# A change to a kernel

A Trainium2 kernel in raw Bass. Each change is traced through the code before it is run; then its result is given, and at the end why.

## The inputs

From the reference program:

~~~python
D_MODEL = 1024
BATCH = 1
SEQ = 1024
DEPTH = 1
DEC_BATCH = 8
DEC_SEQ = 1
PAST_LEN = 8192
PAGE_SIZE = 128
EPS = 1e-6
D_S5 = D_MODEL // 2
S5_GROUP_CH = 16
S5_GROUPS = D_S5 // S5_GROUP_CH
S5_STATE = 64
D_LRU = D_MODEL // 2
LRU_HEADS = 8
LRU_BW = D_LRU // LRU_HEADS
CONV_W = 4
LRU_C = 8.0
PEER_HEADS = 8
PEER_DQ = 256
PEER_DK = PEER_DQ // 2
N_KEYS = 128
N_EXPERTS = N_KEYS * N_KEYS
PEER_TOPK = 16
PEER_BLOCK = 128
D_IN = D_S5 + 2 * D_LRU + 2 * D_MODEL
SPLITS = (D_S5, D_S5 + D_LRU, D_S5 + 2 * D_LRU, D_S5 + 2 * D_LRU + D_MODEL)
kernel_name = "hybrid_s5_rglru_peer_step"
~~~

The reference program's inputs, by name, type and shape:

~~~text
x_prompt: float32 [1, 1024, 1024]
x_sample: float32 [8, 1, 1024]
state_s5_re: float32 [1, 8, 32, 64]
state_s5_im: float32 [1, 8, 32, 64]
state_lru_h: float32 [1, 8, 512]
state_conv: float32 [1, 8, 3, 512]
w_in: float32 [1, 1024, 3584]
s5_lam_re: float32 [1, 32, 64]
s5_lam_im: float32 [1, 32, 64]
s5_log_dt: float32 [1, 32]
s5_b_re: float32 [1, 32, 64, 16]
s5_b_im: float32 [1, 32, 64, 16]
s5_c_re: float32 [1, 32, 16, 64]
s5_c_im: float32 [1, 32, 16, 64]
s5_d: float32 [1, 512]
s5_w_glu: float32 [1, 512, 512]
s5_b_glu: float32 [1, 512]
conv_w: float32 [1, 4, 512]
conv_b: float32 [1, 512]
lru_w_a: float32 [1, 8, 64, 64]
lru_b_a: float32 [1, 8, 64]
lru_w_x: float32 [1, 8, 64, 64]
lru_b_x: float32 [1, 8, 64]
lru_lam: float32 [1, 8, 64]
w_proj_a: float32 [1, 512, 1024]
w_proj_b: float32 [1, 512, 1024]
w_out: float32 [1, 1024, 1024]
norm_mix: float32 [1, 1024]
norm_ffn: float32 [1, 1024]
peer_w_q: float32 [1, 1024, 2048]
peer_keys: float32 [1, 8, 2, 128, 128]
peer_u: float32 [1, 16384, 1024]
peer_v: float32 [1, 16384, 1024]
norm_final: float32 [1024]
~~~

## The kernel

This version passes the check below. Parts that the changes do not touch are left out, as marked.

~~~python
from contextlib import ExitStack
import numpy as np
import concourse.bass as bass
from concourse import mybir
F32 = mybir.dt.float32
U32 = mybir.dt.uint32
I32 = mybir.dt.int32
ALU = mybir.AluOpType
ACT = mybir.ActivationFunctionType
AX = mybir.AxisListType.X
P = 128
D = 1024
KT = D // P
SEQ = 1024
NS = 8
TOK = SEQ + NS
TILES = SEQ // P
C = 256
CH = SEQ // C
N = C + NS
SEG = 64
EPS = 1e-6
DB = 512
QT = DB // P
SJ = 16
CONV = 4
HEADS = 8
TOPK = 16
NKEY = 128
RING = 4
SLOTS = 28 + 4 + 8 + 8 + 16
NEG = -3.0e38
CONSTS = 10
PAIR = 2
BT = HEADS * TOPK // PAIR
BC = 2 * BT
BH = TOPK // PAIR
OWN = 4 * BH
OLD = BC - OWN
SLOT = 2 * HEADS * TOPK
UV = 8
PE4, DVE4 = 3, 1
SB_AT = 104
SA = PAIR * (SB_AT + 1)
U_XL, U_U, U_YL, U_GATE, U_GA, U_GB, U_GLU, U_MIX, U_OUT, U_Q, UNITS = 0, 4, 8, 12, 20, 28, 36, 40, 48, 56, 72
EVACS = 56
AT_GATE, AT_S5, AT_LRU, AT_Y, AT_GLU, AT_MIX, AT_OUT, AT_X2, AT_TR, AT_PROJ, AT_Q = \
    14, 17, 23, 25, 50, 53, 62, 71, 74, 75, 81
SECOND_AT = 10
def at_in(u):
    return 5 * u // 4
def at_ga(m):
    return 16 + 2 * m
def at_s5(jp):
    return AT_S5 + 4 * jp
def at_y(q):
    return AT_Y + 8 * q
def at_gate(q):
    return AT_GATE + q // 2
def at_lru(q):
    return AT_LRU + 8 * q
def at_mix(m):
    return AT_MIX + m
def at_out(k):
    return AT_OUT + 9 * k // 8
def at_proj(h, s):
    return AT_PROJ + 6 * h + 2 * s
def at_scores(h):
    return AT_PROJ + 6 * h + 4
def at_q(h):
    return AT_Q + 6 * h
def final_stage(c, s, prev):
    if BT <= s < BT + 5:
        return c, 0, s - BT
    if s >= BC:
        return c, 1, s - BC
    if s < 5 and prev is not None:
        return prev, 1, s
    return c, 0, None
def on_dve(i):
    return i % 4 == 3
def pe_slots(i):
    return PE4 * (i // 4) + min(i % 4, PE4)
def dve_slots(i):
    return DVE4 * (i // 4)
def slot_unit(l):
    return l if l < 12 else l + 8
def columns(c):
    return C if isinstance(c, int) and c < CH - 1 else N
def need(engine, semaphore, value):
    if not isinstance(value, int) or value > 0:
        engine.wait_ge(semaphore, value)
def interleaved(steps, done):
    def upto(t):
        while done[0] < t:
            next(steps)
            done[0] += 1
    return upto
def spread(batches, c, cp):
    if cp is not None:
        yield from batches(cp, OWN, BC, None)
    yield from batches(c, 0, OWN, cp)
def paced(batches, c, cp):
    return interleaved(spread(batches, c, cp), [OLD if cp is None else 0])
class Arena:
    def __init__(self, tensor, at=0):
        self.tensor, self.at = tensor, at
    def take(self, *dims, dt=F32):
        n = int(np.prod(dims))
        v = self.tensor[:, self.at:self.at + n]
        self.at += n
        if dt != F32:
            v = v.bitcast(dt)
        if len(dims) == 2:
            v = v.rearrange("p (a b) -> p a b", a=dims[0])
        elif len(dims) == 3:
            v = v.rearrange("p (a b c) -> p a b c", a=dims[0], b=dims[1])
        return v
def build(nc, i_, o_):
    with ExitStack() as ctx:
        ARENA = 53100
        arena = ctx.enter_context(nc.sbuf_tensor("arena", [P, ARENA], F32))
        psum = ctx.enter_context(nc.psum_tensor("psum", [P, 8, 512], F32))
        hn_dram = nc.dram_tensor("hn_scratch", (NS, D), F32, kind="Internal").ap()
        s8_dram = nc.dram_tensor("s8_scratch", (NS, HEADS, 2 * NKEY), F32, kind="Internal").ap()
        idx_dram = nc.dram_tensor("idx_scratch", (NS, TOPK, HEADS), U32, kind="Internal").ap()
        g_dram = nc.dram_tensor("g_scratch", (NS, TOPK, HEADS), F32, kind="Internal").ap()
        def sem(name):
            return ctx.enter_context(nc.semaphore(name))
        T = Arena(arena)
# ... lines 131 to 190 left out
        S = Arena(arena, s5_at)
# ... lines 192 to 195 left out
        TA, TB = SEG // 8, 8
        NT = TA + TB + 1
# ... lines 198 to 203 left out
        W = Arena(arena, T.at)
# ... lines 205 to 210 left out
        HJ = SJ // 2
        big, big2 = W.take(HJ, SEG), W.take(HJ, SEG)
        assert W.at <= T.at + UV * 2 * D
        R = Arena(arena, T.at)
        uvring = R.take(UV, 2 * D)
        hn = [R.take(D) for _ in range(2)]
        acc = [R.take(D) for _ in range(2)]
        dg = R.take(2 * PAIR, P)
        idxn = R.take(2 * HEADS, TOPK, dt=U32)
        gn = R.take(2 * HEADS, TOPK)
        dots_ = R.take(4, PAIR)
        ac = R.take(4, PAIR)
        wt = R.take(4, PAIR)
        ss2, rt2 = R.take(1), R.take(1)
        i8 = R.take(TOPK, dt=U32)
# ... lines 226 to 235 left out
        K = Arena(arena, s5_at)
# ... lines 237 to 286 left out
        st_out = sem("st_out")
        pool_at = sem("pool_at")
        dve_at = sem("dve_at")
        act_at = sem("act_at")
        sp_at = sem("sp_at")
        uv_in = [sem(f"uv_in{k}") for k in range(UV)]
        u_used = sem("u_used")
        v_pe = sem("v_pe")
        v_dve = sem("v_dve")
        w_ok, dg_ok = sem("w_ok"), sem("dg_ok")
        second_ok = sem("second_ok")
# ... lines 298 to 308 left out
        PB = [psum[:, 0, :], psum[:, 1, :]]
        SB = [psum[:, 2, :], psum[:, 3, :]]
        YB = [psum[:, 4, :], psum[:, 5, :]]
        OUTB = [PB, YB, SB]
        MIXB = [SB, YB]
        PV = psum[:, 6:8, :]
        PVf = PV.rearrange("p a b -> p (a b)")
        PS = psum[:, 4:6, :]
# ... lines 317 to 319 left out
        def flat(v):
            return v.rearrange("p a b -> p (a b)")
        def halves(v):
            return v.rearrange("p (r n) -> p r n", r=2)
        def parities(v):
            return v.rearrange("p (n r) -> p r n", r=2)
        def rows_of(last):
            return [(0, P, 0), (1, P, P)] + ([(2, NS, C)] if last else [])
        block = ctx.enter_context(nc.Block())
        @block.sync
        def _(sp):
# ... lines 331 to 334 left out
            def load_weights(l):
                width = weights[l].shape[1]
                sp.dma_start(ring[:, l % RING, 0:width], weights[l]).then_inc(slot_in[l % RING], 16)
# ... lines 338 to 345 left out
            def wait(semaphore, value):
                sp.wait_ge(semaphore, value)
                sp.sem_inc(sp_at, 1)
            def load_x(c, last):
                wait(lru_ok, QT * (c + 1))
                if not (isinstance(c, int) and c == 0):
                    wait(y_out[0], 16 * c)
                sp.dma_start(acc[0], i_["x_tok"][bass.ds(c * C, P), :]).then_inc(tok_in, 16)
                sp.dma_start(x_tok[:, 0], i_["x_tok"][bass.ds(c * C + P, P), :]).then_inc(tok_in, 16)
                if last:
                    sp.dma_start(x_tok[0:NS, 1], i_["x_tok"][SEQ:TOK, :]).then_inc(tok_in, 16)
            def chunk(c, last):
                for l in range(RING, SLOTS):
                    if l == 52:
                        wait(x2_ok, 4 * (c + 1) + (2 if last else 0))
                        if last:
                            sp.dma_start(nfs, i_["norm_final"].partition_broadcast(P)).then_inc(nfs_in, 16)
                            wait(hn_ok, 2 * CH + 1)
                            sp.dma_start(hn_dram, hns[0:NS]).then_inc(hns_out, 16)
                        else:
                            n = columns(c + 1)
                            sp.dma_start(hT[:, :, 0:n], i_["xT"][:, :, bass.ds((c + 1) * C, n)]).then_inc(x_in, 16)
                    if l == 48:
                        sp.wait_ge(mix_ok, KT * (c + 1))
                        sp.dma_start(nffn, i_["norm_ffn"].partition_broadcast(P)).then_inc(nf_in, 16)
                    if l >= 48 and l % 2 == 0:
                        h = (l - 48) // 2
                        need(sp, s_mm, HEADS * c + h - 1)
                        sp.dma_start(kb[:, h % 2], i_["keys"][:, 2 * h:2 * h + 2, :]).then_inc(key_in[h % 2], 16)
                    sp.wait_ge(unit, UNITS * c + slot_unit(l - RING) + 1)
                    load_weights(l)
                    if l == 40:
                        load_x(c, last)
                if not last:
                    for l in range(RING):
                        sp.wait_ge(unit, UNITS * c + slot_unit(SLOTS - RING + l) + 1)
                        load_weights(l)
            chunk(0, False)
            with sp.Fori(0, CH - 2) as cp:
                chunk(cp + 1, False)
            chunk(CH - 1, True)
            sp.dma_start(o_["s5_s"], hS).then_inc(st_out, 16)
# ... lines 388 to 401 left out
            sp.wait_ge(hns_out, 16)
            sp.wait_ge(yo_ok, 2 * CH - 1)
            for t in range(NS):
                sp.dma_start(hn[0][16 * t:16 * t + 16], hn_dram[t].partition_broadcast(16)).then_inc(hnS_in, 16)
            sp.wait_ge(yos_ok, 1)
            sp.dma_start(o_["y_sample"], x_tok[0:NS, 1]).then_inc(ys_out, 16)
            sp.wait_ge(ys_out, 16)
            for t in range(2):
                sp.wait_ge(y_out[t], 16 * CH)
            sp.wait_ge(st_out, 16 * 7)
        @block.gpsimd
        def _(pool):
            pool.memset(ident, 0.0).then_inc(cz, 1)
            pool.memset(ones, 1.0).then_inc(const_ok, 1)
            pool.memset(xl[:, :, 0:CONV - 1], 0.0).then_inc(halo_ok, 1)
            pool.wait_ge(cz, 1)
            pool.affine_select(out=ident, in_=ident, compare_op=ALU.not_equal, fill=1.0, base=0,
                               pattern=[[-1, P]], channel_multiplier=1).then_inc(const_ok, 1)
            pool.memset(bp[0], 0.0).then_inc(const_ok, 1)
            pool.memset(bp[1], 0.0).then_inc(const_ok, 1)
            pool.memset(kT, 0.0).then_inc(const_ok, 1)
            for out, pattern, base, mult in ((tau[:, 0:TA], [[2 * TB, TA]], 0, 0), (tau[:, TA:TA + TB], [[2, TB]], 2, 0),
                                             (tau[:, TA + TB:NT], [[1, 1]], 1, 0),
                                             (iota, [[1, 16]], 0, 0), (mk, [[-16, NS]], 0, 1)):
                pool.iota(out, pattern, base=base, channel_multiplier=mult,
                          allow_small_or_imprecise_dtypes=True).then_inc(const_ok, 1)
            def gather(r, column):
                pool.indirect_dma_start(uvring[:, r], None, i_["uv"],
                                        bass.IndirectOffsetOnAxis(column, 0)).then_inc(uv_in[r], 16)
            def gathers(c, first, last):
                for i in range(first, last):
                    if i < SLOT // 2 and i % TOPK == 0:
                        pool.wait_ge(idx_ok, HEADS * c + i // TOPK + 1)
                        pool.sem_inc(pool_at, 1)
                    if on_dve(i):
                        pool.wait_ge(v_dve, dve_slots(SLOT) * c + dve_slots(i) + 1)
                    else:
                        pool.wait_ge(v_pe, pe_slots(SLOT) * c + pe_slots(i) + 1)
                    pool.sem_inc(pool_at, 1)
                    gather(i % UV, flat(idxn)[:, i:i + 1])
            with pool.Fori(0, CH - 1) as c:
                gathers(c, 0, SLOT)
            c = CH - 1
            gathers(c, 0, SA)
            pool.wait_ge(sc_in, 32)
            pool.sem_inc(pool_at, 1)
            for h in range(HEADS):
                i = SA + h
                if on_dve(i):
                    pool.wait_ge(v_dve, dve_slots(SLOT) * c + dve_slots(i) + 1)
                else:
                    pool.wait_ge(v_pe, pe_slots(SLOT) * c + pe_slots(i) + 1)
                pool.sem_inc(pool_at, 1)
                gather(i % UV, iS[:, h:h + 1])
            for h in range(HEADS):
                pool.wait_ge(vs_pe, h + 1)
                pool.sem_inc(pool_at, 1)
                gather((SA + h) % UV, flat(idxn)[:, SA + h:SA + h + 1])
            gathers(c, SA + HEADS, SLOT)
        @block.scalar
        def _(act):
            def af(out, in_, f, **kw):
                return nc.scalar.activation(out, in_, f, **kw)
            def norm_squares(c, n):
                act.wait_ge(x_in, 16 * (c + 1))
                need(act, hn_ok, 2 * c)
                af(ga[:, :, 0:n], hT[:, :, 0:n], ACT.Square).then_inc(sq_ok, 1)
            def norm_root(c, n):
                act.wait_ge(ms_ok, c + 1)
                af(rstd[:, 0:n], rstd[:, 0:n], ACT.Sqrt).then_inc(rt_ok, 1)
            def weigh(c, b):
                r = b % 4
                act.wait_ge(u_used, SLOT * c + PAIR * (b + 1))
                af(ac[:, r], dots_[:, r], ACT.Gelu_apprx_tanh)
                act.drain()
                for k in range(PAIR):
                    i = PAIR * b + k
                    ins = af(wt[:, r, k:k + 1], ac[:, r, k:k + 1], ACT.Copy, scale=flat(gn)[:, i:i + 1])
                if on_dve(i):
                    ins.then_inc(w_ok, 1)
                act.drain()
                act.wait_ge(v_pe, pe_slots(SLOT) * c + pe_slots(PAIR * (b - 1)) + 2 * PE4)
                for k in range(PAIR):
                    if not on_dve(PAIR * b + k):
                        ins = af(dg[:, PAIR * (b % 2) + k], ident, ACT.Copy, scale=wt[:, r, k:k + 1])
                ins.then_inc(dg_ok, 1)
            def batches(c, lo, hi, prev):
                for s in range(lo, hi):
                    fc, t, stage = final_stage(c, s, prev)
                    if stage == 0:
                        act.dma_start(hn[t], i_["norm_final"].partition_broadcast(P)).then_inc(fin_in[t], 16)
                    elif stage == 1:
                        act.wait_ge(add_ok, 2 * fc + t + 1)
                        af(PVf, acc[t], ACT.Square, accum_out=ss2).then_inc(sum_ok, 1)
                    elif stage == 2:
                        act.wait_ge(fm_ok, 2 * fc + t + 1)
                        af(rt2, ss2, ACT.Sqrt).then_inc(fr_ok, 1)
                    elif stage == 4:
                        act.wait_ge(yo_ok, 2 * fc + t + 1)
                        act.sem_inc(act_at, 1)
                        act.dma_start(o_["y_prompt"][bass.ds(fc * C + t * P, P), :], acc[t]).then_inc(y_out[t], 16)
                    if s == SECOND_AT:
                        if prev is not None:
                            act.wait_ge(y_out[1], 16 * c)
                            act.wait_ge(yo_ok, 2 * c)
                        af(acc[1], x_tok[:, 0], ACT.Copy)
                        af(hn[1], hn1, ACT.Copy).then_inc(second_ok, 1)
                    if s < BC:
                        weigh(c, s)
                    yield
            def sample():
                act.wait_ge(sc_in, 32)
                for h in range(0, HEADS, PAIR):
                    act.wait_ge(us_used, h + PAIR)
                    af(acS[:, h:h + PAIR], accS[:, h:h + PAIR], ACT.Gelu_apprx_tanh)
                    act.drain()
                    for k in range(PAIR):
                        af(wS[:, h + k:h + k + 1], acS[:, h + k:h + k + 1], ACT.Copy, scale=gS[:, h + k:h + k + 1])
                    act.drain()
                    for k in range(PAIR):
                        af(w8[:, h + k], mk2, ACT.Copy, scale=wS[:, h + k:h + k + 1]).then_inc(w8_ok, 1)
            def sample_squares():
                act.wait_ge(adds_ok, 1)
                af(PSf[0:NS], x_tok[0:NS, 1], ACT.Square, accum_out=ss[0:NS, 0:1]).then_inc(sums_ok, 1)
            def sample_root():
                act.wait_ge(fms_ok, 1)
                af(ss[0:NS, 1:2], ss[0:NS, 0:1], ACT.Sqrt).then_inc(frs_ok, 1)
            def z(c, q, last, upto):
                upto(at_y(q))
                act.wait_ge(y_mm, SJ // 2 * c + 2 * q + 2)
                if q == 0:
                    need(act, second_ok, c)
                ins = af(parities(yS[:, q, 0:C]), halves(YB[q % 2][:, 0:C]), ACT.Gelu_apprx_tanh)
                if last:
                    ins = af(yS[:, q, C:N], YB[q % 2][:, C:N], ACT.Gelu_apprx_tanh)
                ins.then_inc(z_ok, 1)
            def soft(n, rows, tiles):
                act.wait_ge(cs_ok, n + 1)
                for t in range(tiles):
                    ins = af(en[0:rows, t], esh[0:rows, t], ACT.Exp, accum_out=esum[0:rows, t:t + 1])
                ins.then_inc(exp_ok, 1)
            def chunk(c, cp, last):
                n = N if last else C
                first = cp is None
                upto = paced(batches, c, cp)
# ... lines 547 to 587 left out
                for m in range(2 * KT):
# ... lines 589 to 598 left out
                    act.wait_ge(unit, UNITS * c + U_GA + m + 1)
                    dst = (ga if m < KT else gb)[:, m % KT, 0:n]
                    af(dst, PB[m % 2][:, 0:n], ACT.Sigmoid).then_inc(evac, 1)
                z(c, QT - 1, last, upto)
# ... lines 603 to 608 left out
                for t, rn, r0 in rows_of(last):
# ... lines 610 to 612 left out
                    act.drain()
                act.sem_inc(sq2_ok, 1)
                upto(AT_X2 + 1)
                act.wait_ge(ms2_ok, c + 1)
# ... lines 617 to 619 left out
                act.drain()
                act.sem_inc(rt2_ok, 1)
                upto(AT_TR)
                act.wait_ge(tr_ok, c + 1)
# ... lines 624 to 627 left out
                act.drain()
                act.sem_inc(tr_ev, 1)
                for h in range(HEADS):
                    for s in range(2):
                        upto(at_proj(h, s))
                        act.wait_ge(unit, UNITS * c + U_Q + 2 * h + s + 1)
                        af(qT[:, s, 0:n], PB[s][:, 0:n], ACT.Copy).then_inc(evac, 1)
                        if h == 2 and not last:
                            if s == 0:
                                norm_squares(c + 1, columns(c + 1))
                            else:
                                norm_root(c + 1, columns(c + 1))
                    if h:
# ... lines 641 to 649 left out
                    act.drain()
                    act.sem_inc(s_ev, 1)
                    if last:
                        act.dma_start(s8_dram[:, h, :], flat(sS8[0:NS])).then_inc(s8_out, 16)
                upto(at_q(HEADS - 1) + 3)
                soft(HEADS * c + HEADS - 1, P, 2)
                upto(BC)
                if last:
                    act.wait_ge(s8_out, 16 * HEADS)
                    act.dma_start(flat(sS[0:NS * HEADS, 0:2]), s8_dram.rearrange("t h k -> (t h) k")).then_inc(s8_in, 16)
                    soft(HEADS * CH, NS * HEADS, 1)
            act.sem_inc(sum_ok, 1)
            norm_squares(0, C)
            norm_root(0, C)
            act.wait_ge(const_ok, CONSTS)
            chunk(0, None, False)
            with act.Fori(0, CH - 2) as cp:
                chunk(cp + 1, cp, False)
            chunk(CH - 1, CH - 2, True)
            for s, _ in enumerate(batches(CH - 1, OWN, BC + 5, None), OWN):
                if s == SB_AT:
                    sample()
                elif s == SB_AT + 3:
                    sample_squares()
                elif s == SB_AT + 4:
                    sample_root()
        @block.vector
        def _(dve):
            V = nc.vector
            def tt(out, a, b, op):
                return V.tensor_tensor(out, a, b, op)
            def ts(out, a, s1, s2=None, op0=ALU.mult, op1=ALU.add):
                if s2 is None:
                    return V.tensor_scalar(out, a, s1, None, op0)
                return V.tensor_scalar(out, a, s1, s2, op0, op1)
            def stt(out, a, s1, b, op0=ALU.mult, op1=ALU.add):
                return V.scalar_tensor_tensor(out=out, in0=a, scalar=s1, in1=b, op0=op0, op1=op1)
            def chain(*steps):
                for f in steps:
                    f()
                    dve.drain()
            def norm_mean(c, n):
                dve.wait_ge(ss_ok, c + 1)
                ts(rstd[:, 0:n], SB[0][:, 0:n], 1.0 / D, EPS).then_inc(ms_ok, 1)
            def norm_scale(c, n):
                dve.wait_ge(rt_ok, c + 1)
                V.reciprocal(rstd[:, 0:n], rstd[:, 0:n])
                dve.drain()
                for k in range(KT):
                    stt(hT[:, k, 0:n], hT[:, k, 0:n], nmix[:, k:k + 1], rstd[:, 0:n], ALU.mult, ALU.mult).then_inc(hT_ok, 1)
            dve.memset(carr, 0.0)
            dve.memset(lcar, 0.0)
            dve.wait_ge(par_in, 16 * 12)
            norm_mean(0, C)
            norm_scale(0, C)
            dve.wait_ge(const_ok, CONSTS)
            ts(mk2, mk, 0.0, None, ALU.is_ge)
            dve.drain()
            ts(mk, mk, 16.0, None, ALU.is_lt)
            dve.drain()
            tt(mk2, mk2, mk, ALU.mult)
            dve.drain()
            dve.sem_inc(v_dve, 2 * DVE4)
            LN2H, LN2L = 0.693359375, -2.12194440e-4
            MAGIC = 12582912.0
            chain(
                lambda: ts(e0, ldt, -87.0, 88.0, ALU.max, ALU.min),
                lambda: ts(e1, e0, 1.4426950408889634, MAGIC, ALU.mult, ALU.add),
                lambda: ts(e1, e1, MAGIC, None, ALU.subtract),
                lambda: V.scalar_tensor_tensor(out=e2, in0=e1, scalar=-LN2H, in1=e0, op0=ALU.mult, op1=ALU.add),
                lambda: V.scalar_tensor_tensor(out=e2, in0=e1, scalar=-LN2L, in1=e2, op0=ALU.mult, op1=ALU.add),
                lambda: ts(e3, e2, 1.0 / 5040, 1.0 / 720),
            )
            for coef in (1.0 / 120, 1.0 / 24, 1.0 / 6, 0.5, 1.0, 1.0):
                chain(lambda: tt(e3, e3, e2, ALU.mult), lambda: ts(e3, e3, 1.0, coef))
            chain(
                lambda: ts(e1, e1, 127.0, 8388608.0, ALU.add, ALU.mult),
                lambda: V.tensor_copy(ei, e1),
                lambda: tt(e5, e3, ei.bitcast(F32), ALU.mult),
                lambda: tt(th, lim, e5, ALU.mult),
                lambda: tt(e0, lre, e5, ALU.mult),
                lambda: ts(e0, e0, -0.5),
            )
            zl = [ztmp[:, :, k] for k in range(6)]
            chain(
                lambda: ts(zl[2], lam, -1.0),
                lambda: tt(zl[3], lam, zl[2], ALU.min),
                lambda: V.tensor_copy(zl[0], zl[3]),
                lambda: ts(zl[5], zl[2], 0.0, None, ALU.max),
            )
            dve.sem_inc(set_a, 1)
            def bt3(a):
                return a.unsqueeze(2).to_broadcast([P, SJ, NT])
# ... lines 743 to 745 left out
            chain(
# ... lines 747 to 761 left out
                lambda: tt(q1, q1, q2, ALU.add),
                lambda: ts(q0, q0, -3.1415925, 3.1415925, ALU.max, ALU.min),
                lambda: ts(q1, q1, -3.1415925, 3.1415925, ALU.max, ALU.min),
            )
            dve.sem_inc(set_a, 1)
            dve.wait_ge(set_b, 1)
            chain(
# ... lines 769 to 814 left out
            def over(a, n):
                return a.unsqueeze(2).to_broadcast([P, SJ, n])
            ts(craw[:, 1], craw[:, 1], -1.0)
            for dst, fr, fi in ((bp[0], gre, gim), (bp[1], fre, fim)):
                for part, (x, y, op) in enumerate(((0, 1, ALU.subtract), (1, 0, ALU.add))):
# ... lines 820 to 825 left out
                    dve.drain()
            dve.sem_inc(bp_ok, 1)
            for half in range(SJ // HJ):
                js = slice(HJ * half, HJ * half + HJ)
                def small(part, axis, js=js):
                    v = sc[:, part, js, 0:TA] if axis == 0 else sc[:, part, js, TA:TA + TB]
                    return v.unsqueeze(3 if axis == 0 else 2).to_broadcast([P, HJ, TA, TB])
                b4 = [x.rearrange("p j (a b) -> p j a b", a=TA) for x in (big, big2)]
                for dst, (p0, p1), (p2, p3), op in ((cosT, (1, 1), (0, 0), ALU.subtract),
# ... lines 835 to 840 left out
            def c_tables():
# ... lines 842 to 851 left out
                dve.drain()
                dve.sem_inc(s5_ok, 1)
            def sample_states():
                w0, w1 = [flat(v)[:, 0:SJ * NS].rearrange("p (a b) -> p a b", b=NS) for v in (rc, rs)]
# ... lines 856 to 861 left out
                for q in range(QT):
                    for k in range(CONV - 1):
                        if k == 0:
                            ts(cSmp[:, q], sconv[:, q, 0], convw[:, q:q + 1], convb[:, q:q + 1])
                        else:
                            stt(cSmp[:, q], sconv[:, q, k], convw[:, 4 * k + q:4 * k + q + 1], cSmp[:, q])
                        dve.drain()
            def conv(c, q, last):
                n = N if last else C
                dve.wait_ge(evac, EVACS * c + U_XL + q + 1)
                ts(xc[:, q, 0:C], xl[:, q, 0:C], convw[:, q:q + 1], convb[:, q:q + 1])
                dve.drain()
                for k in range(1, CONV):
                    w = convw[:, 4 * k + q:4 * k + q + 1] if k < CONV - 1 else convw3[:, q:q + 1]
                    stt(xc[:, q, 0:C], xl[:, q, k:k + C], w, xc[:, q, 0:C])
                    dve.drain()
                if last:
                    stt(xc[:, q, C:N], xl[:, q, 3 + C:3 + N], convw3[:, q:q + 1], cSmp[:, q])
                    dve.drain()
                dve.sem_inc(conv_ok, 1)
            def s5(c, jp):
                js = slice(2 * jp, 2 * jp + 2)
# ... lines 884 to 897 left out
                def scan(k, part, jj, start):
                    j = 2 * jp + jj
                    v = by2[2][:, jj, part, k]
                    V.tensor_tensor_scan(v, mag2[:, j:j + 1].to_broadcast([P, SEG]), v, start, ALU.mult, ALU.add)
# ... lines 902 to 926 left out
                dve.drain()
                dve.sem_inc(h_ok, 1)
            def lru(c, q, last):
                n = N if last else C
                if q == 0:
                    dve.wait_ge(tanh_ok, c + 1)
# ... lines 933 to 953 left out
                dve.drain()
                dve.sem_inc(lru_ok, 1)
            def topk(n, rows, tiles, weights, experts):
                K2 = 2 * tiles
                src, M, O = sS[0:rows, 0:K2], sM[0:rows, 0:K2], oh[0:rows, 0:K2]
                SV, SI, IA = sv[0:rows, 0:K2], si[0:rows, 0:K2], iab[0:rows, 0:K2]
                X1, X2, CT, PO = cd[0:rows, 0:tiles], cd2[0:rows, 0:tiles], ct[0:rows, 0:tiles], pos[0:rows, 0:tiles]
                A, EN, RS = ab[0:rows, 0:tiles], en[0:rows, 0:tiles], ersum[0:rows, 0:tiles]
# ... lines 962 to 989 left out
                dve.drain()
                tt(esh[0:rows, 0:tiles], CT, CT[:, :, 0:1].to_broadcast([rows, tiles, 16]), ALU.subtract).then_inc(cs_ok, 1)
                for t in range(tiles):
                    V.max_index(PO[:, t, rest], CT[:, t, rest], X2[:, t])
                dve.drain()
                yield
                ts(A[:, :, 0], PO, 4, None, ALU.logical_shift_right)
                ts(A[:, :, 1], PO, 15, None, ALU.bitwise_and)
                dve.drain()
                O4 = O.rearrange("p k (a b) -> p k a b", a=16)
                for k in range(K2):
                    tt(O4[:, k], A[:, k // 2, k % 2].unsqueeze(2).to_broadcast([rows, 16, 16]),
                       iota[0:rows].unsqueeze(1).to_broadcast([rows, 16, 16]), ALU.is_equal)
                dve.drain()
                for k in range(K2):
                    tt(O4[:, k], O4[:, k], SI[:, k].unsqueeze(1).to_broadcast([rows, 16, 16]), ALU.mult)
                dve.drain()
                for t in range(tiles):
                    V.reduce_sum(IA[:, 2 * t:2 * t + 2], O4[:, 2 * t:2 * t + 2], AX)
                dve.wait_ge(exp_ok, n + 1)
                V.reciprocal(RS, esum[0:rows, 0:tiles])
                dve.drain()
                for t in range(tiles):
                    ts(weights(t), EN[:, t], RS[:, t:t + 1])
                    stt(experts(t), IA[:, 2 * t], float(NKEY), IA[:, 2 * t + 1])
                dve.drain()
                yield
            def add_sums(c, t):
                dve.drain()
                dve.wait_ge(v_pe, pe_slots(SLOT) * c + pe_slots(SLOT // 2) * (t + 1) + 2 * PE4)
                tt(acc[t], PVf, acc[t], ALU.add).then_inc(add_ok, 1)
            def mean_square(c, t):
                dve.wait_ge(sum_ok, 2 * c + t + 2)
                ts(ss2, ss2, 1.0 / D, EPS).then_inc(fm_ok, 1)
            def scale_y(c, t):
                dve.wait_ge(fr_ok, 2 * c + t + 1)
                V.reciprocal(rt2, rt2)
                dve.drain()
                dve.wait_ge(fin_in[t], 16 * (c + 1))
                stt(acc[t], acc[t], rt2[:, 0:1], hn[t], ALU.mult, ALU.mult).then_inc(yo_ok, 1)
            def dots(c, b):
                for k in range(PAIR):
                    i = PAIR * b + k
                    again = 1 if isinstance(c, int) and c == CH - 1 and i >= SA else 0
                    dve.wait_ge(uv_in[i % UV], 16 * (SLOT // UV * c + i // UV + 1 + again))
                    u = uvring[:, i % UV, 0:D]
                    V.tensor_tensor_reduce(out=u, in0=u, in1=hn[i // (SLOT // 2)], scale=1.0, scalar=0.0, op0=ALU.mult,
                                           op1=ALU.add, accum_out=dots_[:, b % 4, k:k + 1]).then_inc(u_used, 1)
            def row(c, b):
                i = PAIR * b + PAIR - 1
                if on_dve(i):
                    t = i // (SLOT // 2)
                    dve.drain()
                    dve.wait_ge(w_ok, dve_slots(SLOT) * c + dve_slots(i) + 1)
                    stt(acc[t], uvring[:, i % UV, D:2 * D], wt[:, b % 4, PAIR - 1:PAIR], acc[t]).then_inc(v_dve, 1)
            def batches(c, lo, hi, prev):
                for s in range(lo, hi):
                    fc, t, stage = final_stage(c, s, prev)
                    if stage == 1:
                        add_sums(fc, t)
                    elif stage == 2:
                        mean_square(fc, t)
                    elif stage == 3:
                        scale_y(fc, t)
                    if s == BT:
                        dve.wait_ge(second_ok, c + 1)
                    if s < BC:
                        dots(c, s)
                    if 0 < s <= BC:
                        row(c, s - 1)
                    elif s == 0 and prev is not None:
                        row(prev, BC - 1)
                    yield
            def sample():
                dve.wait_ge(hnS_in, 16 * NS)
                for h in range(HEADS):
                    r = (SA + h) % UV
                    dve.wait_ge(uv_in[r], 16 * (SLOT // UV * (CH - 1) + (SA + h) // UV + 1))
                    u = uvring[:, r, 0:D]
                    V.tensor_tensor_reduce(out=u, in0=u, in1=hn[0], scale=1.0, scalar=0.0, op0=ALU.mult,
                                           op1=ALU.add, accum_out=accS[:, h:h + 1]).then_inc(us_used, 1)
            def sample_sums():
                dve.wait_ge(vs_pe, HEADS)
                tt(x_tok[0:NS, 1], PSf[0:NS], x_tok[0:NS, 1], ALU.add).then_inc(adds_ok, 1)
            def sample_mean():
                dve.wait_ge(sums_ok, 1)
                ts(ss[0:NS, 0:1], ss[0:NS, 0:1], 1.0 / D, EPS).then_inc(fms_ok, 1)
            def sample_scale():
                dve.wait_ge(frs_ok, 1)
                V.reciprocal(ss[0:NS, 1:2], ss[0:NS, 1:2])
                dve.drain()
                dve.wait_ge(nfs_in, 16)
                stt(x_tok[0:NS, 1], x_tok[0:NS, 1], ss[0:NS, 1:2], nfs[0:NS], ALU.mult, ALU.mult).then_inc(yos_ok, 1)
            def chunk(c, cp, last):
                n = N if last else C
                upto = paced(batches, c, cp)
                if last:
                    sample_states()
                for q in range(QT):
                    upto(at_in(U_XL + q) + 1)
                    conv(c, q, last)
                if not last:
                    V.tensor_copy(xl[:, :, 0:3], xl[:, :, C:C + 3]).then_inc(halo_ok, 1)
                if cp is None:
# ... lines 1094 to 1117 left out
                dve.wait_ge(unit, UNITS * c + U_Q)
                dve.wait_ge(tok_in, 16 * (2 * (c + 1) + (1 if last else 0)))
                for t, rn, r0 in rows_of(last):
                    for half in range(2):
# ... lines 1122 to 1127 left out
                dve.drain()
                dve.sem_inc(ms2_ok, 1)
                upto(AT_X2 + 2)
                dve.wait_ge(rt2_ok, c + 1)
# ... lines 1132 to 1137 left out
                for h in range(HEADS):
                    upto(at_q(h))
                    dve.wait_ge(s_ev, HEADS * c + h + 1)
                    dve.sem_inc(dve_at, 1)
                    for third, _ in enumerate(topk(HEADS * c + h, P, 2, lambda t, h=h: gn[:, HEADS * t + h],
                                                   lambda t, h=h: idxn[:, HEADS * t + h])):
                        if h == 1 and not last:
                            if third == 1:
                                norm_mean(c + 1, columns(c + 1))
                            elif third == 2:
                                norm_scale(c + 1, columns(c + 1))
                        if third < 2:
                            upto(at_q(h) + 2 * third + 2)
                    dve.sem_inc(idx_ok, 1)
                upto(BC)
                if last:
                    dve.wait_ge(s8_in, 16)
                    for _ in topk(HEADS * CH, NS * HEADS, 1, lambda t: g8[0:NS * HEADS], lambda t: i8[0:NS * HEADS]):
                        pass
                    dve.sem_inc(i8_ok, 1)
            chunk(0, None, False)
            with dve.Fori(0, CH - 2) as cp:
                chunk(cp + 1, cp, False)
            chunk(CH - 1, CH - 2, True)
            for s, _ in enumerate(batches(CH - 1, OWN, BC + 5, None), OWN):
                if s == SB_AT:
                    sample()
                elif s == SB_AT + 3:
                    sample_sums()
                elif s == SB_AT + 4:
                    sample_mean()
                elif s == SB_AT + 5:
                    sample_scale()
        @block.tensor
        def _(pe):
            mm = nc.tensor.matmul
            def norm_sum(c, n):
                pe.wait_ge(sq_ok, c + 1)
                for k in range(KT):
                    ins = mm(SB[0][:, 0:n], ones, ga[:, k, 0:n], start=(k == 0), stop=(k == KT - 1))
                ins.then_inc(ss_ok, 1)
            def slot(c, l):
                pe.wait_ge(slot_in[l % RING], 16 * (SLOTS // RING * c + l // RING + 1))
                return ring[:, l % RING, :]
            def project(c, u, l, rhs, k, n):
                w = slot(c, l)
                e = u if u < U_MIX else u - 16
                if u not in (U_Q, U_Q + 1):
                    need(pe, evac, EVACS * c + e - 1)
                for t in range(k):
                    ins = mm(PB[u % 2][:, 0:n], w[:, P * t:P * t + P], rhs[:, t, 0:n], start=(t == 0), stop=(t == k - 1))
                ins.then_inc(unit, 1)
            def s5_in(c, j):
                o, q, jp = 32 * (j % 4), j // 4, j // 2
                if j % 2 == 0 and jp >= 1:
                    pe.wait_ge(bu_read, SJ // 2 * c + jp)
                pe.wait_ge(evac, EVACS * c + U_U + q + 1)
                for part in range(2):
                    for r in range(2):
                        ins = mm(SB[j % 2][:, 2 * SEG * part:2 * SEG * part + 2 * SEG], wT[o:o + 32, QT * (2 * r + part) + q],
                                 uS[o:o + 32, q, 2 * SEG * r:2 * SEG * r + 2 * SEG], start=(r == 0), stop=(r == 1))
                if j % 2 == 1:
                    ins.then_inc(bu_ok, 1)
            def s5_out(c, jp, n):
                q = jp // 2
                if jp % 2 == 0:
                    if q >= 2:
                        pe.wait_ge(z_ok, QT * c + q - 1)
                    mm(YB[q % 2][:, 0:n], kT[:, q], uS[:, q, 0:n], start=True, stop=False)
                    mm(YB[q % 2][:, 2 * SEG:C], kT[:, QT + q], uS[:, q, 0:2 * SEG], start=False, stop=False)
                pe.wait_ge(h_ok, SJ // 2 * c + jp + 1)
                for jj in range(2):
                    j = 2 * jp + jj
                    o = 32 * (j % 4)
                    for part in range(2):
                        if n > C:
                            mm(YB[q % 2][o:o + 32, C:N], cT[:, part, j], s0[:, part, j], start=False, stop=False)
                        for r in range(2):
                            ins = mm(YB[q % 2][o:o + 32, 2 * SEG * r:2 * SEG * r + 2 * SEG], cT[:, 2 * r + part, j],
                                     hb[jp % 2][:, part, jj, 0:2 * SEG], start=False, stop=(part == 1 and r == 1))
                ins.then_inc(y_mm, 1)
            def tables():
                pe.wait_ge(bp_ok, 1)
                pe.wait_ge(const_ok, CONSTS)
                for k, bank in enumerate(SB + YB):
                    for j in range(SJ):
                        o = 32 * (j % 4)
                        ins = mm(bank[o:o + 32, P * (j // 4):P * (j // 4) + P], bp[k // 2][:, k % 2, j], ident, start=True, stop=True)
                ins.then_inc(bt_mm, 1)
                for d in range(2):
                    for j in range(SJ):
                        o, at = 32 * (j % 4), 32 * (j // 4)
                        for part in range(2):
                            ins = mm(PV[o:o + 32, d, at:at + 32], bp[1 - d][:, part, j], craw[:, part, j],
                                     start=(part == 0), stop=(part == 1))
                ins.then_inc(bt_mm, 1)
            def values(c, b):
                if b % BT == 0:
                    pe.wait_ge(sum_ok, 2 * c + b // BT + 1)
                pe.wait_ge(dg_ok, BC * c + b + 1)
                for k in range(PAIR):
                    i = PAIR * b + k
                    if not on_dve(i):
                        j = i % (SLOT // 2)
                        for half in range(2):
                            at = D + 512 * half
                            ins = mm(PV[:, half], dg[:, PAIR * (b % 2) + k], uvring[:, i % UV, at:at + 512],
                                     start=(j == 0), stop=(pe_slots(j + 1) == pe_slots(SLOT // 2)))
                        ins.then_inc(v_pe, 1)
            def batches(c, lo, hi, prev):
                for s in range(lo, hi):
                    if 0 < s <= BC:
                        values(c, s - 1)
                    elif s == 0 and prev is not None:
                        values(prev, BC - 1)
                    yield
            def sample():
                for h in range(HEADS):
                    pe.wait_ge(w8_ok, h + 1)
                    for half in range(2):
                        at = D + 512 * half
                        ins = mm(PS[0:NS, half], w8[:, h], uvring[:, (SA + h) % UV, at:at + 512],
                                 start=(h == 0), stop=(h == HEADS - 1))
                    ins.then_inc(vs_pe, 1)
            def chunk(c, cp, last):
                n = N if last else C
                upto = paced(batches, c, cp)
                pe.wait_ge(hT_ok, KT * (c + 1))
                for u in range(U_GATE):
                    upto(at_in(u))
                    project(c, u, u, hT, KT, n)
                for u in range(U_GATE, U_GA):
                    q, s = divmod(u - U_GATE, 2)
                    if s == 0:
                        upto(at_gate(q))
                        pe.wait_ge(conv_ok, QT * c + q + 1)
                    pe.wait_ge(evac, EVACS * c + u - 1)
# ... lines 1275 to 1329 left out
                upto(AT_TR)
                pe.wait_ge(hn_ok, 2 * (c + 1) + (1 if last else 0))
                for t, rn, r0 in rows_of(last):
                    for k in range(KT):
                        if t == 2:
                            dst = psum[:, 0, NS * k:NS * k + NS]
                        else:
                            dst = psum[:, 2 + 2 * t + k // 4, P * (k % 4):P * (k % 4) + P]
                        ins = nc.tensor.transpose(dst, hn_at[t][0:rn, P * k:P * k + P], ident[0:rn, 0:rn])
                ins.then_inc(tr_ok, 1)
                pe.wait_ge(tr_ev, c + 1)
                for h in range(HEADS):
                    for s in range(2):
                        upto(at_proj(h, s))
                        project(c, U_Q + 2 * h + s, 48 + 2 * h + s, gb, KT, n)
                        if h == 2 and s == 0 and not last:
                            norm_sum(c + 1, columns(c + 1))
                    upto(at_scores(h))
                    pe.wait_ge(evac, EVACS * c + 40 + 2 * h + 2)
                    pe.wait_ge(key_in[h % 2], 16 * (HEADS // 2 * c + h // 2 + 1))
                    if h >= 2:
                        pe.wait_ge(s_ev, HEADS * c + h - 1)
                    for t, rn, r0 in rows_of(last):
                        for s in range(2):
                            dst = SB[h % 2][0:rn, NKEY * s:NKEY * s + NKEY] if t == 2 else \
                                YB[h % 2][:, NKEY * (2 * t + s):NKEY * (2 * t + s) + NKEY]
                            ins = mm(dst, qT[:, s, r0:r0 + rn], kb[:, h % 2, s], start=True, stop=True)
                    ins.then_inc(s_mm, 1)
                upto(BC)
            pe.wait_ge(const_ok, CONSTS)
            norm_sum(0, C)
            pe.wait_ge(bd_in, 16)
            pe.wait_ge(par_in, 16 * 12)
            pe.sem_inc(v_pe, 2 * PE4)
            chunk(0, None, False)
            with pe.Fori(0, CH - 2) as cp:
                chunk(cp + 1, cp, False)
            chunk(CH - 1, CH - 2, True)
            for s, _ in enumerate(batches(CH - 1, OWN, BC + 1, None), OWN):
                if s == SB_AT + 1:
                    sample()
def kernel(**inputs):
    import concourse.bacc as bacc
    from concourse.bass_utils import run_bass_kernel_spmd
    a = {k: np.asarray(v) for k, v in inputs.items()}
    x = np.concatenate([a["x_prompt"][0], a["x_sample"][:, 0]], axis=0)
    def states(v):
        v = v.reshape((SJ, 2, 64) + v.shape[2:])
        return np.moveaxis(v, 0, 2).reshape((P, SJ) + v.shape[3:])
    def chans(v):
        v = v.reshape(v.shape[:-1] + (-1, P))
        return np.moveaxis(np.moveaxis(v, -1, 0), -1, 1)
    def tiles(w):
        k, m = w.shape
        return w.reshape(k // P, P, m // P, P).transpose(2, 1, 0, 3).reshape(m // P, P, k)
    w_in = tiles(a["w_in"][0])
    order = list(range(4, 8)) + list(range(0, 4)) + list(range(8, 28))
    gate = np.stack([a["lru_w_a"][0], a["lru_w_x"][0]])
    bd = np.zeros((P, QT, 2, P), np.float32)
    c_raw = np.zeros((P, 2, SJ, 32), np.float32)
    c_all = [states(a[n][0].transpose(0, 2, 1)) for n in ("s5_c_re", "s5_c_im")]
    for g2 in range(2):
        r = slice(64 * g2, 64 * g2 + 64)
# ... lines 1393 to 1418 left out
    outs = {"y_prompt": (SEQ, D), "y_sample": (NS, D), "s5_s": (P, 2, SJ, NS), "s5_p": (P, 2, SJ),
            "lru_p": (P, QT), "lru_s": (P, QT, NS), "conv_p": (P, QT, 3), "conv_s": (P, QT, 3, NS)}
    nc = bacc.Bacc("TRN2", target_bir_lowering=False, num_devices=1)
    i_ = {k[3:]: nc.dram_tensor(k, v.shape, F32, kind="ExternalInput").ap() for k, v in ins.items()}
    o_ = {k: nc.dram_tensor(f"out_{k}", s, F32, kind="ExternalOutput").ap() for k, s in outs.items()}
# ... lines 1424 to 1426 left out
    def unstate(v):
        v = v.reshape((2, 64, SJ) + v.shape[2:])
        return np.moveaxis(v, 2, 0).reshape((32, 64) + v.shape[3:])
# ... lines 1430 to 1436 left out
~~~

## The check

Each version is built for the chip and then run in the instruction-level simulator with its race detector on. The run must end, and the outputs must be finite and agree with the reference within bounds. A version can fail by a data race, a semaphore race, a deadlock, NaN or inf, wrong values, a read of memory that it has not written, or a refusal by the build. The simulator fills memory that was never written with NaN and refuses most reads of bytes that still belong to an earlier tile.

## Change 1, to the kernel above

~~~diff
--- before.py
+++ after.py
@@ -39,7 +39,6 @@
 OLD = BC - OWN
 SLOT = 2 * HEADS * TOPK
 UV = 8
-PE4, DVE4 = 3, 1
 SB_AT = 104
 SA = PAIR * (SB_AT + 1)
 U_XL, U_U, U_YL, U_GATE, U_GA, U_GB, U_GLU, U_MIX, U_OUT, U_Q, UNITS = 0, 4, 8, 12, 20, 28, 36, 40, 48, 56, 72
@@ -78,11 +77,16 @@
         return prev, 1, s
     return c, 0, None
 def on_dve(i):
-    return i % 4 == 3
+    step = i // PAIR % BC
+    if step < 32 or step >= 112:
+        return False
+    return i % 4 == 3 if 48 <= step < 80 else i % 2 == 1
 def pe_slots(i):
-    return PE4 * (i // 4) + min(i % 4, PE4)
+    if i < 0:
+        return pe_slots(SLOT + i) - pe_slots(SLOT)
+    return sum(not on_dve(j) for j in range(i))
 def dve_slots(i):
-    return DVE4 * (i // 4)
+    return i - pe_slots(i)
 def slot_unit(l):
     return l if l < 12 else l + 8
 def columns(c):
@@ -428,16 +432,18 @@
             def gather(r, column):
                 pool.indirect_dma_start(uvring[:, r], None, i_["uv"],
                                         bass.IndirectOffsetOnAxis(column, 0)).then_inc(uv_in[r], 16)
+            def wait_free(c, i):
+                if on_dve(i - UV):
+                    pool.wait_ge(v_dve, dve_slots(SLOT) * c + dve_slots(i - UV) + 1)
+                else:
+                    pool.wait_ge(v_pe, pe_slots(SLOT) * c + pe_slots(i - UV) + 1 + UV)
+                pool.sem_inc(pool_at, 1)
             def gathers(c, first, last):
                 for i in range(first, last):
                     if i < SLOT // 2 and i % TOPK == 0:
                         pool.wait_ge(idx_ok, HEADS * c + i // TOPK + 1)
                         pool.sem_inc(pool_at, 1)
-                    if on_dve(i):
-                        pool.wait_ge(v_dve, dve_slots(SLOT) * c + dve_slots(i) + 1)
-                    else:
-                        pool.wait_ge(v_pe, pe_slots(SLOT) * c + pe_slots(i) + 1)
-                    pool.sem_inc(pool_at, 1)
+                    wait_free(c, i)
                     gather(i % UV, flat(idxn)[:, i:i + 1])
             with pool.Fori(0, CH - 1) as c:
                 gathers(c, 0, SLOT)
@@ -447,11 +453,7 @@
             pool.sem_inc(pool_at, 1)
             for h in range(HEADS):
                 i = SA + h
-                if on_dve(i):
-                    pool.wait_ge(v_dve, dve_slots(SLOT) * c + dve_slots(i) + 1)
-                else:
-                    pool.wait_ge(v_pe, pe_slots(SLOT) * c + pe_slots(i) + 1)
-                pool.sem_inc(pool_at, 1)
+                wait_free(c, i)
                 gather(i % UV, iS[:, h:h + 1])
             for h in range(HEADS):
                 pool.wait_ge(vs_pe, h + 1)
@@ -480,7 +482,7 @@
                 if on_dve(i):
                     ins.then_inc(w_ok, 1)
                 act.drain()
-                act.wait_ge(v_pe, pe_slots(SLOT) * c + pe_slots(PAIR * (b - 1)) + 2 * PE4)
+                act.wait_ge(v_pe, pe_slots(SLOT) * c + pe_slots(PAIR * (b - 1)) + UV)
                 for k in range(PAIR):
                     if not on_dve(PAIR * b + k):
                         ins = af(dg[:, PAIR * (b % 2) + k], ident, ACT.Copy, scale=wt[:, r, k:k + 1])
@@ -709,7 +711,6 @@
             dve.drain()
             tt(mk2, mk2, mk, ALU.mult)
             dve.drain()
-            dve.sem_inc(v_dve, 2 * DVE4)
             LN2H, LN2L = 0.693359375, -2.12194440e-4
             MAGIC = 12582912.0
             chain(
@@ -1016,7 +1017,7 @@
                 yield
             def add_sums(c, t):
                 dve.drain()
-                dve.wait_ge(v_pe, pe_slots(SLOT) * c + pe_slots(SLOT // 2) * (t + 1) + 2 * PE4)
+                dve.wait_ge(v_pe, pe_slots(SLOT) * c + pe_slots(SLOT // 2 * (t + 1)) + UV)
                 tt(acc[t], PVf, acc[t], ALU.add).then_inc(add_ok, 1)
             def mean_square(c, t):
                 dve.wait_ge(sum_ok, 2 * c + t + 2)
@@ -1238,11 +1239,11 @@
                 for k in range(PAIR):
                     i = PAIR * b + k
                     if not on_dve(i):
-                        j = i % (SLOT // 2)
+                        last = i - i % (SLOT // 2) + SLOT // 2
                         for half in range(2):
                             at = D + 512 * half
                             ins = mm(PV[:, half], dg[:, PAIR * (b % 2) + k], uvring[:, i % UV, at:at + 512],
-                                     start=(j == 0), stop=(pe_slots(j + 1) == pe_slots(SLOT // 2)))
+                                     start=(i % (SLOT // 2) == 0), stop=(pe_slots(i + 1) == pe_slots(last)))
                         ins.then_inc(v_pe, 1)
             def batches(c, lo, hi, prev):
                 for s in range(lo, hi):
@@ -1360,7 +1361,7 @@
             norm_sum(0, C)
             pe.wait_ge(bd_in, 16)
             pe.wait_ge(par_in, 16 * 12)
-            pe.sem_inc(v_pe, 2 * PE4)
+            pe.sem_inc(v_pe, UV)
             chunk(0, None, False)
             with pe.Fori(0, CH - 2) as cp:
                 chunk(cp + 1, cp, False)
~~~

### Trace

1. The diff, hunk by hunk.
 - `PE4, DVE4` are removed.
 - `on_dve`, `pe_slots` and `dve_slots` get a new pattern that depends on the step.
 - Pool gets `wait_free(c, i)`, used in `gathers` and in the sample gathers. It touches `v_dve`, `v_pe`, `pool_at` and the ring `uvring`.
 - `weigh` changes its `v_pe` threshold, which guards `dg`.
 - The vector engine loses `dve.sem_inc(v_dve, 2 * DVE4)`.
 - `add_sums` changes its `v_pe` threshold, which guards `PV` (banks 6 and 7).
 - `values` gets new `start` and `stop` expressions.
 - The PE seed becomes `pe.sem_inc(v_pe, UV)`.

2. Constants: BT = 8*16/2 = 64, BC = 128, SLOT = 256, BH = 8, OWN = 32, OLD = 96, SB_AT = 104, SA = 210. Slots on the vector engine are odd i at steps 32..47 (16 slots), i%4==3 at steps 48..79 (16), and odd i at steps 80..111 (32). That makes 64 in all, with 192 on PE. The first half holds 24 vector slots and 104 PE slots.

3. Does `wait_free` count right at the ends? For i = 0, i-8 = -8, step -4 % 128 = 124, so it is on PE. `pe_slots(-8)` = 184 - 192 = -8, and the threshold is 192c - 8 + 1 + 8 = 192c + 1. At c = 0 the seed 8 meets it. At c = 1 it needs 193, which is the seed 8 plus 185 PE slots, so slot 248 of the previous chunk has been used. For a middle trip, i = 73 has i-8 = 65, step 32, on the vector engine; `dve_slots(65)` = 0, so the threshold is 64c + 1, the first row of that chunk. With no seed on `v_dve`, that is exact. Generic counting holds.

4. `weigh` at b = 0: `pe_slots(-2)` = -2, threshold 192c + 6, meaning batch 126 of the previous chunk is done. Batch b reuses `dg` pair b%2 last read by batch b-2, so the count matches. Slot 2b is always on PE, so `ins` before `dg_ok` is a `dg` write.

5. Do steps 0..31 and 112..127, which now have no `w_ok` wait, leave `dots_[:, b % 4]` unprotected? `dots(b+4)` waits `uv_in` for slot 2b+8. That gather waited `v_pe` for slot 2b, whose matmul waited `dg_ok` of batch b, which follows the Gelu read in `weigh(b)`. The chain orders the rewrite. `wt` slots: ACT rewrites them at b+4 after `u_used` of `dots(b+4)`, issued on the vector queue after `row(b)`. That queue is strict FIFO by the Trainium skill's TensorE page.

6. `gn`: row 14 (batches 112..119) is rewritten after `upto(at_q(6) + 4)` = 121, when all 96 old steps and own steps up to 24 have run. Own `dots(3)` already implies the previous chunk's batch 127. Nothing is exposed there.

7. `add_sums`: t = 0 waits 192c + 104 + 8 and t = 1 waits 192c + 192 + 8, both all PE slots of the half. Slot 127 is a row executed at s = 64, before `add_sums` at s = 65. In `values`, `start` falls on i = 0 and 128, `stop` on i = 126 (127 being a vector slot) and i = 255. Each half's accumulation opens and closes once per bank.

8. Does the denser use of the vector engine break pacing? At step s, `row(s - 1)` waits `w_ok` of batch s-1, which ACT produces at its own step s-1. Conv stops show it: T = 2 needs ACT's step 0, T = 4 needs ACT's step 2. The ACT stops there, and those in the middle of `chunk`, are partly left out; the printed lines show no cycle there.

9. The tail remains, where `sample()` is inserted between steps. The loop `for s, _ in enumerate(batches(CH - 1, OWN, BC + 5, None), OWN)` runs its body after the generator has yielded for that s. At s = 104 the generator has executed `dots(c, 104)` and `row(c, 103)`. Then `if s == SB_AT: sample()` runs. `row(c, 104)` belongs to s = 105, so it is issued on the vector queue after all of `sample()`.

10. What does `sample()` on the vector engine need? For h = 7 the slot is SA + 7 = 217, r = 217 % 8 = 1, and the line `dve.wait_ge(uv_in[r], 16 * (SLOT // UV * (CH - 1) + (SA + h) // UV + 1))` asks for 16*(96 + 27 + 1) = 1984. Loads into ring slot 1 through slot 209 give 16*(96 + 26 + 1) = 1968. The missing 16 must come from the sample gather for i = 217.

11. Pool issues that gather after `wait_free(c, 217)`, which tests `on_dve(209)`. Slot 209 is step 104; 104 lies in 80..111 and 209 is odd, so it is on the vector engine. `dve_slots(209)` = 16 + 16 + 24 = 56 (the last term for steps 80..103). The wait is v_dve >= 64*3 + 56 + 1 = 249.

12. What is `v_dve` at that point? Three full chunks give 192 and rows through batch 103 give 56, so 248. The 249th increment can come only from `row(c, 104)`, whose `stt` carries `.then_inc(v_dve, 1)`. Nothing else increments `v_dve`, since the startup `sem_inc` is gone. The vector queue stands at the `uv_in[1]` wait inside `sample()`; Pool stands at `v_dve` 249; the row that would free Pool is behind the blocked wait.

13. Could this close under the old pattern while failing now? Under `i % 4 == 3`, 209 % 4 = 1, so slot 209 was a PE slot, freed by `values(c, 104)` at PE's s = 105, before PE's own `sample()`; slot 207 was freed by `row(c, 103)` at s = 104, before the vector `sample()`. The new pattern moves exactly the last slot of batch 104 behind `sample()`. Slots 203, 205 and 207 (rows 101..103) are still freed in time, so the gathers for h = 0 to 6 go out and the stop is at h = 7.

14. Weighing: the counts, ring reuse, `dg`, `dots_`, `gn` and `PV` are all ordered, and no earlier fault is visible. The cycle in steps 9 to 12 is fixed by program order on two queues, so it occurs on every schedule, late in the last chunk. The forecast is a deadlock, with Pool waiting on `v_dve` and the vector engine on `uv_in[1]`.

Verdict before the run: it deadlocks (chance of passing: 3 in 100).

### Result

The version deadlocked.

~~~text
DeadlockException: Deadlock detected!
simulate(): machine quiescent with 47 timeline(s) still parked — deadlock:
  core 0 I-14477: parked on SemWait { wait: SyncWait { sync_type: semaphore, id: 158, ant_name: Some("uv_in1"), wait_mode: sem_ge_imm, wait_value: Some(1984), wait_reg: None }, receive_overhead_ns: 7 }
  core 0 I-19386: parked on SemWait { wait: SyncWait { sync_type: semaphore, id: 188, ant_name: Some("w8_ok"), wait_mode: sem_ge_imm, wait_value: Some(7), wait_reg: None }, receive_overhead_ns: 29 }
[cut]
~~~

## Trying a fix

Steps 9 to 13 found this: `uv_in1` parked at 1984 is the vector `sample()` waiting for slot 217, whose gather waits for `row(c, 104)`. Slot 209 must be freed before that `sample()`; returning only its step to PE does so and leaves every queue's order alone.

~~~diff
--- before.py
+++ after.py
@@ -79,5 +79,5 @@
 def on_dve(i):
     step = i // PAIR % BC
-    if step < 32 or step >= 112:
+    if step < 32 or step >= 112 or step == SB_AT:
         return False
     return i % 4 == 3 if 48 <= step < 80 else i % 2 == 1
~~~

Slot 209 is now freed by `values(c, 104)`, which PE runs before its own `sample()`, so the gather for slot 217 can go out. All thresholds derive from `on_dve`: a chunk now has 63 vector and 193 PE slots, and the first half keeps its counts. `dg_ok` still follows a PE slot in every batch. The remaining risk is a race or a value fault in the tail that the deadlock hid; the printed waits show none. Chance of passing: 88 in 100.

The patched version passed the check.

The run confirms that the cycle is gone and that no further fault shows in the check; it was not run on a chip. The patch cures the fault and gives up one vector slot of 64 in each chunk. "must be freed before that `sample()`" is too strong: PE may free slot 209 while the vector `sample()` waits. "All thresholds derive from `on_dve`" holds for `v_pe`, `v_dve` and `w_ok`, not for `uv_in` or `u_used`.

## Why change 1 failed

A wait placed on an in-order queue can never be met if its release hangs on an instruction issued later on the same queue. This rests on the code's program order and semaphore counts; a chip would hang too, as VectorE's queue is strict FIFO by the Trainium skill's TensorE page. Before the change, `i % 4 == 3` left slot 209 to PE, whose `values(c, 104)` needs no row behind the vector `sample()`.

The trace in hindsight. The forecast of the trace was right, and steps 9 to 12 decided it. Step 13 correctly names what protected the old pattern.

Step 8 is loosely closed: its "Conv stops" example leaves the pacing unproved and rests on left-out lines of `chunk`. The patched version, which keeps the pattern except for slot 209, passed and so removes that doubt as far as the checker sees. The same holds for the seeds and for the `dg`, `gn` and `PV` arguments of steps 3 to 7.

To carry over. When a change moves which engine frees a ring slot, recheck each place where a block such as `sample()` is inserted into that engine's queue: each instruction on that queue that frees a slot for a load must be issued before the block's wait for that load.
